# A change to a kernel

A Trainium2 kernel in raw Bass for eight cores. Each change is traced through the code before it is run; then its result is given, and at the end why.

## The inputs

From the reference program:

~~~python
D_MODEL = 1024
BATCH = 8
SEQ = 4096
DEPTH = 2
MLSTM_HEADS = 4
MLSTM_HEAD_DIM = D_MODEL // 8
MLSTM_WIDTH = MLSTM_HEADS * MLSTM_HEAD_DIM
MLSTM_CHUNK = 64
MLA_HEADS = 4
MLA_NOPE_DIM = D_MODEL // 8
MLA_ROPE_DIM = 64
MLA_V_DIM = D_MODEL // 8
MLA_Q_LORA = D_MODEL // 4
MLA_KV_LORA = D_MODEL // 8
MLA_WIDTH = MLA_HEADS * MLA_V_DIM
ROPE_THETA = 10000.0
ATTN_BLOCK = 128
POOL_WINDOWS = (2, 4, 8, 16)
POOL_GROUPS = len(POOL_WINDOWS)
POOL_GROUP_DIM = D_MODEL // POOL_GROUPS
FFN_DIM = ((8 * D_MODEL // 3 + 127) // 128) * 128
CONV_WIDTH = 3
LN_EPS = 1e-5
RMS_EPS = 1e-6
DEEPNORM_ALPHA = (2 * DEPTH) ** 0.25
DEEPNORM_BETA = (8 * DEPTH) ** -0.25
N_EVEN = (DEPTH + 1) // 2
N_ODD = DEPTH // 2
IN_SIZES = (MLSTM_WIDTH, MLSTM_WIDTH, MLSTM_WIDTH, MLSTM_WIDTH, MLSTM_HEADS, MLSTM_HEADS,
            MLA_Q_LORA, MLA_KV_LORA, MLA_ROPE_DIM)
IN_COLS = sum(IN_SIZES)
def setup_inputs(seed: int = 0) -> dict:
    key = jax.random.key(seed)
    ks = jax.random.split(key, 24)
    f32 = jnp.float32
    def nrm(k, shape, scale):
        return jax.random.normal(k, shape, f32) * scale
    x = jax.random.normal(ks[0], (BATCH, SEQ, D_MODEL), f32)
    positions = (jnp.arange(SEQ, dtype=jnp.int32)[None, :]
                 + jax.random.randint(ks[1], (BATCH, 1), 0, 1024, dtype=jnp.int32))
    v_lo = 2 * MLSTM_WIDTH
    even_w_in = nrm(ks[2], (N_EVEN, D_MODEL, IN_COLS), D_MODEL ** -0.5)
    even_w_in = even_w_in.at[..., v_lo:v_lo + MLSTM_WIDTH].multiply(DEEPNORM_BETA)
    even_b_igate = -2.0 + nrm(ks[3], (N_EVEN, MLSTM_HEADS), 0.1)
    even_b_fgate = jnp.linspace(3.0, 6.0, MLSTM_HEADS, dtype=f32)[None] + nrm(ks[4], (N_EVEN, MLSTM_HEADS), 0.1)
    even_mlstm_norm = 1.0 + nrm(ks[5], (N_EVEN, MLSTM_WIDTH), 0.05)
    even_q_norm = 1.0 + nrm(ks[6], (N_EVEN, MLA_Q_LORA), 0.05)
    even_kv_norm = 1.0 + nrm(ks[7], (N_EVEN, MLA_KV_LORA), 0.05)
    even_w_uq = nrm(ks[8], (N_EVEN, MLA_Q_LORA, MLA_HEADS * (MLA_NOPE_DIM + MLA_ROPE_DIM)), MLA_Q_LORA ** -0.5)
    w_ukv = nrm(ks[9], (N_EVEN, MLA_KV_LORA, MLA_HEADS, MLA_NOPE_DIM + MLA_V_DIM), MLA_KV_LORA ** -0.5)
    even_w_ukv = w_ukv.at[..., MLA_NOPE_DIM:].multiply(DEEPNORM_BETA).reshape(N_EVEN, MLA_KV_LORA, -1)
    even_w_out = nrm(ks[10], (N_EVEN, MLSTM_WIDTH + MLA_WIDTH, D_MODEL), DEEPNORM_BETA * (MLSTM_WIDTH + MLA_WIDTH) ** -0.5)
    odd_pool_w = nrm(ks[11], (N_ODD, POOL_GROUPS, POOL_GROUP_DIM, POOL_GROUP_DIM), DEEPNORM_BETA * POOL_GROUP_DIM ** -0.5)
    odd_layer_scale = 1.0 + nrm(ks[12], (N_ODD, D_MODEL), 0.1)
    ffn_w_up = nrm(ks[13], (DEPTH, D_MODEL, 2 * FFN_DIM), DEEPNORM_BETA * D_MODEL ** -0.5)
    ffn_conv_w = nrm(ks[14], (DEPTH, CONV_WIDTH, 2 * FFN_DIM), CONV_WIDTH ** -0.5)
    ffn_conv_b = nrm(ks[15], (DEPTH, 2 * FFN_DIM), 0.02)
    ffn_w_down = nrm(ks[16], (DEPTH, FFN_DIM, D_MODEL), DEEPNORM_BETA * FFN_DIM ** -0.5)
    ln_mix_g = 1.0 + nrm(ks[17], (DEPTH, D_MODEL), 0.05)
    ln_mix_b = nrm(ks[18], (DEPTH, D_MODEL), 0.02)
    ln_ffn_g = 1.0 + nrm(ks[19], (DEPTH, D_MODEL), 0.05)
    ln_ffn_b = nrm(ks[20], (DEPTH, D_MODEL), 0.02)
    return {"x": x, "positions": positions,
            "even_w_in": even_w_in, "even_b_igate": even_b_igate, "even_b_fgate": even_b_fgate,
            "even_mlstm_norm": even_mlstm_norm, "even_q_norm": even_q_norm, "even_kv_norm": even_kv_norm,
            "even_w_uq": even_w_uq, "even_w_ukv": even_w_ukv, "even_w_out": even_w_out,
            "odd_pool_w": odd_pool_w, "odd_layer_scale": odd_layer_scale,
            "ffn_w_up": ffn_w_up, "ffn_conv_w": ffn_conv_w, "ffn_conv_b": ffn_conv_b, "ffn_w_down": ffn_w_down,
            "ln_mix_g": ln_mix_g, "ln_mix_b": ln_mix_b, "ln_ffn_g": ln_ffn_g, "ln_ffn_b": ln_ffn_b}
~~~

## The kernel

This version passes the check below. Parts that the changes do not touch are left out, as marked.

~~~python
import numpy as np
import concourse.bass as bass
import concourse.mybir as mybir
from concourse.bass_utils import run_bass_kernel_spmd
F32 = mybir.dt.float32
BF16 = mybir.dt.bfloat16
I32 = mybir.dt.int32
ALU = mybir.AluOpType
AF = mybir.ActivationFunctionType
AX = mybir.AxisListType
D = 1024
S = 4096
# ... lines 13 to 18 left out
SIZE = {F32: 4, BF16: 2, I32: 4}
# ... lines 20 to 25 left out
class Arena:
# ... lines 27 to 30 left out
    def alloc(self, name, shape, dtype):
        nb = SIZE[dtype]
        for k in shape[1:]:
            nb *= k
        off = (self.off + 31) // 32 * 32
        assert off + nb <= ARENA_HI, ("SBUF overflow", name, off, nb)
        self.off = off + nb
# ... lines 38 to 41 left out
        self.sem = sem
        self.n = 0
    def one(self):
        self.n += 1
        return 1
# ... lines 47 to 57 left out
def interleave(gens):
    gens = [g for g in gens if g is not None]
# ... lines 60 to 68 left out
def mixer_memory(nc, A, ps):
# ... lines 70 to 74 left out
    m.by.update(
# ... lines 76 to 90 left out
        yT=a("yT", [128, 8, 128], BF16), st=a("st", [128, 16], F32), rc=a("rc", [128, 4], F32),
        xr=[a("xr", [128, D], F32) for _ in range(2)])
# ... lines 93 to 102 left out
WIN_GROUPS = ((2048, 2440), (0, 512), (512, 1024), (1024, 2048))
def setup_pool(p, s, own, m, c, prm, load_xb):
# ... lines 105 to 110 left out
    for k, (lo, hi) in enumerate(WIN_GROUPS[0:3]):
        p.dma_start(out=m.win[:, :, lo:hi], in_=w_in_v[:, :, lo:hi]).then_inc(s.win_loaded[k], 16)
# ... lines 113 to 129 left out
    lo, hi = WIN_GROUPS[3]
    for k in range(0, 8, 4):
        p.dma_start(out=m.win[:, k:k + 4, lo:hi], in_=w_in_v[:, k:k + 4, lo:hi]).then_inc(s.win_loaded[3], 16)
# ... lines 133 to 166 left out
def setup_vector(v, s, own, m):
# ... lines 168 to 176 left out
    v.scalar_tensor_tensor(m.ang[:], m.kf[:], -6.28125, m.ang[:], op0=ALU.mult, op1=ALU.add).then_inc(own.sem, own.one())
    v.wait_ge(own.sem, own.n)
    v.scalar_tensor_tensor(m.ang[:], m.kf[:], -float(2 * np.pi - 6.28125), m.ang[:], op0=ALU.mult,
                           op1=ALU.add).then_inc(own.sem, own.one())
    v.wait_ge(own.sem, own.n)
    v.tensor_scalar(m.r2[:], m.ang[:], PI / 2, None, op0=ALU.add).then_inc(own.sem, own.one())
    for r in (m.r2, m.ang):
# ... lines 184 to 186 left out
        v.scalar_tensor_tensor(r[:], m.kf[:], -2 * PI, r[:], op0=ALU.mult, op1=ALU.add).then_inc(own.sem, own.one())
# ... lines 188 to 190 left out
        v.scalar_tensor_tensor(r[:], m.kf[:], 2 * PI, r[:], op0=ALU.mult, op1=ALU.add).then_inc(s.angle_ready, 1)
        v.wait_ge(s.angle_ready, 1 if r is m.r2 else 2)
# ... lines 193 to 314 left out
        bank, q = m.ps[2 + g % 3], m.qT[i % 2]
# ... lines 316 to 487 left out
def mixer_vector(v, s, own, m):
# ... lines 489 to 491 left out
    def project(r, beat):
        t, g, cs = r, m.gA[r % 2], m.cs[r % 2]
        if beat == 0:
# ... lines 495 to 499 left out
            v.tensor_tensor(g[:, 0:8], use_bank(m, r, U_CQ)[:, 0:8], m.bg[:], op=ALU.add).then_inc(s.gates_ready, 1)
        elif beat == 4:
            v.wait_ge(s.cq_squared, t + 1)
            v.tensor_reduce(m.gC[:, 0:1], m.csq[:, 0:256], AX.X, ALU.add).then_inc(own.sem, own.one())
            v.tensor_reduce(m.gC[:, 1:2], m.csq[:, 256:384], AX.X, ALU.add).then_inc(s.cq_sums_ready, 1)
        elif beat == 6:
# ... lines 506 to 508 left out
            v.tensor_tensor(g[:, 20:24], g[:, 0:4], g[:, 12:16], op=ALU.add).then_inc(s.gates_cum_ready, 1)
# ... lines 510 to 536 left out
        elif beat == 16:
# ... lines 538 to 542 left out
            v.tensor_tensor(m.krT[:, t * 128:(t + 1) * 128], m.rk[:, 0, :], m.rk[:, 1, :], op=ALU.add).then_inc(s.kr_ready, 1)
# ... lines 544 to 550 left out
    def remember(r, beat):
# ... lines 552 to 570 left out
        elif beat == 9:
            for h in range(4):
# ... lines 573 to 577 left out
                v.scalar_tensor_tensor(m.U32[:, h, :], m.U32[:, h, :], m.ebt[(u - 1) % 3][:, h:h + 1], o, op0=ALU.mult,
                                       op1=ALU.add).then_inc(s.state_summed, 1)
        elif beat == 10:
            v.wait_ge(s.hm_squared, u + 1)
            v.tensor_reduce(gB[:, 8:12], m.sq[:], AX.X, ALU.add).then_inc(s.hm_sums_ready, 1)
# ... lines 583 to 604 left out
    def map_out(r, beat):
        w = r - 2
        xr, st = m.xr[w % 2], m.st
        if beat in (8, 11):
# ... lines 609 to 612 left out
            v.scalar_tensor_tensor(xr[:, n * 512:(n + 1) * 512], xr[:, n * 512:(n + 1) * 512], ALPHA,
                                   use_bank(m, r, U_W1 if n else U_W0)[:, :], op0=ALU.mult, op1=ALU.add).then_inc(s.mixed_ready, 1)
        elif beat == 12:
# ... lines 616 to 618 left out
            v.bn_stats(st[:, 0:6], xr[:, 0:512]).then_inc(own.sem, own.one())
        elif beat == 13:
            v.bn_stats(st[:, 6:12], xr[:, 512:1024]).then_inc(own.sem, own.one())
            v.wait_ge(own.sem, own.n)
            v.bn_aggr(st[:, 12:14], st[:, 0:12]).then_inc(s.mixed_var_ready, 1)
    def shift(w):
        v.wait_ge(s.mixed_scaled, w + 1)
        xr = m.xr[w % 2]
        v.tensor_tensor(xr[:], xr[:], m.gb[:, 1, :], op=ALU.add).then_inc(s.mixed_normed, 1)
# ... lines 628 to 645 left out
def mixer_scalar(a, s, own, m):
    def exp_scores(i, n):
# ... lines 648 to 652 left out
        a.activation(m.PT[g % 3][:, 0:nn], m.ps[2 + g % 3][:, 0:nn], AF.Exp, scale=ATT_SCALE).then_inc(s.p_ready, 1)
    def project(r, beat):
        t, g = r, m.gA[r % 2]
        if beat == 0:
# ... lines 657 to 660 left out
            a.activation(m.cq32[:], use_bank(m, r, U_CQ)[:, 8:392], AF.Copy).then_inc(s.cq_ready, 1)
            a.activation(g[:, 8:12], g[:, 4:8], AF.Exp, scale=-1.0).then_inc(own.sem, own.one())
            a.wait_ge(own.sem, own.n)
            a.activation(g[:, 8:12], g[:, 8:12], AF.Ln, bias=m.cst[:, 0:1]).then_inc(s.softplus_ready, 1)
        elif beat == 2:
# ... lines 666 to 668 left out
            a.activation(m.qmT[t % 2][:].rearrange("p h t -> p (h t)"), use_bank(m, r, U_QM)[:, :], AF.Copy).then_inc(s.qm_ready, 1)
        elif beat == 4:
# ... lines 671 to 673 left out
            a.activation(m.kmT[:].rearrange("p h t -> p (h t)"), use_bank(m, r, U_KM)[:, :], AF.Copy).then_inc(s.km_ready, 1)
        elif beat == 7:
            a.wait_ge(s.gates_cum_ready, t + 1)
            a.activation(g[:, 24:28], g[:, 20:24], AF.Exp, bias=m.cst[:, 1:2]).then_inc(own.sem, own.one())
            a.activation(g[:, 28:32], g[:, 12:16], AF.Exp, scale=-1.0).then_inc(own.sem, own.one())
            if t >= 2:
                a.wait_ge(s.state_summed, 4 * (t - 1))
            a.activation(m.ebt[t % 3][:], g[:, 16:20], AF.Exp, scale=-1.0).then_inc(s.decay_ready, 1)
        elif beat == 13:
            a.wait_ge(s.qn_summed, t + 1)
            a.activation(m.qT[t % 2][:, 0:4, :].rearrange("p h t -> p (h t)"), use_bank(m, r, U_UQN)[:, :], AF.Copy).then_inc(
                s.qn_ready, 1)
        elif beat == 14:
            a.wait_ge(s.og_summed, t + 1)
            a.activation(m.og[:], use_bank(m, r, U_OG)[:, :], AF.Exp, scale=-1.0).then_inc(s.og_exp_ready, 1)
            a.wait_ge(s.og_exp_ready, t + 1)
            a.activation(m.og[:], m.og[:], AF.Ln, bias=m.cst[:, 0:1]).then_inc(own.sem, own.one())
        elif beat == 15:
            a.wait_ge(own.sem, own.n)
            a.activation(m.og[:], m.og[:], AF.Exp, scale=-1.0).then_inc(s.og_ready, 1)
        elif beat == 17:
# ... lines 695 to 697 left out
            a.activation(m.knT[:, :, t * 128:(t + 1) * 128], use_bank(m, r, U_KN)[:, :].rearrange("p (h t) -> p h t", h=4),
                         AF.Copy).then_inc(s.kn_ready, 1)
    def remember(r, beat):
        u = r - 1
        if beat == 5:
            for j in range(2):
# ... lines 704 to 706 left out
                a.activation(m.Xs[:, 2 * j:2 * j + 2, :].rearrange("p h d -> p (h d)"), use_bank(m, r, U_NUM + j)[:, 0:258],
                             AF.Copy).then_inc(s.mnum_ready, 1)
    def map_out(r, beat):
        w = r - 2
        if beat == 3:
            a.wait_ge(s.y_transposed, w + 1)
            a.activation(m.yT[:].rearrange("p c t -> p (c t)"), bf(use_bank(m, r, U_YT)), AF.Copy).then_inc(s.yT_ready, 1)
        elif beat == 18:
            a.wait_ge(s.mixed_rstd_ready, w + 1)
            xr = m.xr[w % 2]
            a.activation(xr[:], xr[:], AF.Identity, bias=m.st[:, 15:16], scale=m.st[:, 14:15]).then_inc(s.mixed_centred, 1)
# ... lines 718 to 736 left out
def mixer_pool(p, s, own, m, x, bf_weights):
    def project(r, beat):
# ... lines 739 to 748 left out
        elif beat == 5:
# ... lines 750 to 754 left out
            p.tensor_scalar(gC[:, 2:4], gC[:, 2:4], RMS_EPS, None, op0=ALU.add).then_inc(own.sem, own.one())
# ... lines 756 to 769 left out
        elif beat == 17:
# ... lines 771 to 773 left out
            p.tensor_tensor(q[0:64, :, 0, :], m.rq[0:64, 0, :, :], m.rq[0:64, 1, :, :], op=ALU.add).then_inc(own.sem, own.one())
            p.wait_ge(own.sem, own.n)
            p.tensor_tensor(q[64:128, :, 1, :], m.rq[64:128, 0, :, :], m.rq[64:128, 1, :, :], op=ALU.add).then_inc(s.qr_ready, 1)
            p.wait_ge(s.qr_ready, t + 1)
    def remember(r, beat):
# ... lines 779 to 784 left out
        elif beat == 11:
# ... lines 786 to 791 left out
            p.tensor_scalar(gB[:, 16:20], gB[:, 16:20], 1.0 / 128, RMS_EPS, op0=ALU.mult, op1=ALU.add).then_inc(
# ... lines 793 to 805 left out
    def rstd(w):
        st = m.st
        p.wait_ge(s.mixed_var_ready, w + 1)
        p.tensor_scalar(st[:, 14:15], st[:, 13:14], LN_EPS, None, op0=ALU.add).then_inc(own.sem, own.one())
        p.wait_ge(own.sem, own.n)
        p.tensor_tensor(st[:, 14:15], st[:, 14:15], m.cst[:, 2:3], op=ALU.pow).then_inc(own.sem, own.one())
        p.wait_ge(own.sem, own.n)
        p.tensor_tensor(st[:, 15:16], st[:, 12:13], st[:, 14:15], op=ALU.mult).then_inc(own.sem, own.one())
        p.wait_ge(own.sem, own.n)
        p.tensor_scalar(st[:, 15:16], st[:, 15:16], -1.0, None, op0=ALU.mult).then_inc(s.mixed_rstd_ready, 1)
    def scale(w):
        p.wait_ge(s.mixed_centred, w + 1)
        xr = m.xr[w % 2]
        p.tensor_tensor(xr[:], xr[:], m.gb[:, 0, :], op=ALU.mult).then_inc(s.mixed_scaled, 1)
    for r in range(NT + 2):
        u = r - 1
        for beat in range(BEATS):
# ... lines 823 to 828 left out
            if r >= 3 and beat == 0:
                scale(r - 3)
    scale(NT - 1)
    p.wait_ge(s.ffn_weights_cast, 16 * len(bf_weights))
def mixer_sync(q, s, m, x, x1, tab):
# ... lines 834 to 840 left out
    def load_xr(w):
        if w >= 2:
            q.wait_ge(s.mixed_stored[w % 2], 16 * (w // 2))
        q.dma_start(out=m.xr[w % 2][:], in_=x[w * 128:(w + 1) * 128, :]).then_inc(s.xr_loaded[w % 2], 16)
    def store(w):
        q.wait_ge(s.mixed_normed, w + 1)
        q.dma_start(out=x1[w * 128:(w + 1) * 128, :], in_=m.xr[w % 2][:]).then_inc(s.mixed_stored[w % 2], 16)
    load_cs(0)
    load_xr(0)
    load_xr(1)
    for r in range(NT + 2):
        if r + 1 < NT:
            load_cs(r + 1)
        if r >= 3:
            store(r - 3)
            if r - 1 < NT:
                load_xr(r - 1)
    store(NT - 1)
    for b in range(2):
        q.wait_ge(s.mixed_stored[b], 16 * (NT // 2))
TT = 512
NTT = S // TT
TILES = 2 * NTT
# ... lines 864 to 883 stand in the diff
        tt, sl = divmod(g, SLOTS)
        if tt < TILES:
# ... lines 886 to 892 stand in the diff
USE_AT = {u: n for n, u in enumerate(USE_LIST)}
def shared_bank(f, *use):
    return f.ps[BANKS[USE_AT[use] % 4]]
def wait_shared_bank(e, s, *use):
    n = USE_AT[use] - 4
    if n < 0:
        return
    kind, tt, k = USE_LIST[n]
    if kind == "up":
        e.wait_ge(s.conv_summed, tt * 44 + k + 1)
    elif kind == "turn":
        e.wait_ge(s.fxT_ready, 4 * tt + k + 1)
    elif kind == "poolA":
        e.wait_ge(s.pT_ready, 2 * (4 * tt + k) + 1)
    elif kind == "poolB":
        e.wait_ge(s.pT_ready, 2 * (4 * tt + k) + 2)
    elif kind == "mapA":
        e.wait_ge(s.pool_added, 2 * (4 * tt + k) + 1)
    else:
        e.wait_ge(s.pool_added, 2 * (4 * tt + k) + 2)
def trunk_memory(A, ps):
    a = A.alloc
    f = Named(
        ps=ps, wup=a("wup", [128, 8, 2 * FF], BF16), cw=[a("cw", [128, 44, 4], F32) for _ in range(2)],
        gain=[a("gain", [128, D], F32) for _ in range(2)], shift=a("shift", [128, D], F32),
        brow=a("brow", [128, D], BF16), ones=a("onesb", [128, 128], BF16), pw=a("pw", [128, 8, 256], BF16),
        Wc=a("Wc", [128, 4, 128], BF16), Wc0=a("Wc0", [128, 4, 128], BF16), Wp=a("Wp", [128, 4, 128], BF16),
        hT=a("hT", [128, HROWS, TT], BF16), xT=[a("xT", [128, 8, TT], BF16) for _ in range(2)],
# ... lines 921 to 927 stand in the diff
    end = A.off
    A.off = xr0
    f.by.update(stg=a("stg", [128, 8, 256], F32), lsb=a("lsb", [128, D], F32), idf=a("idf", [128, 128], F32),
                tmp=a("tmp", [128, 128], F32), rcn=a("rcn", [128, 128], F32), rci=a("rci", [128, 128], I32),
                brs=a("brs", [128, 512], F32), brm=a("brm", [128, 512], BF16))
    assert A.off <= end
    A.off = end
    return f
def trunk_tensor(e, s, f, c):
    def transposes(tt, k):
        m = 4 * tt + k
        e.wait_ge(s.xbs_loaded[m % 2], 16 * (m // 2 + 1))
        wait_shared_bank(e, s, "turn", tt, k)
        o = bf(shared_bank(f, "turn", tt, k))
        for q in range(8):
            t = e.transpose(o[:, q * 128:(q + 1) * 128], f.xb[m % 2][:, q * 128:(q + 1) * 128], c.ident[:])
        t.then_inc(s.fx_transposed, 1)
    def up(tt, sl):
        j, half = divmod(sl, 2)
        if tt % NTT == 0 and sl % 4 == 0:
            e.wait_ge(s.wup_loaded[j // 2], 64 * (tt // NTT + 1))
        if sl == 0:
            e.wait_ge(s.fxT_ready, 4 * (tt + 1))
        wait_shared_bank(e, s, "up", tt, sl)
        jj = j + 22 * half
        for q in range(8):
            t = e.matmul(shared_bank(f, "up", tt, sl)[:, :], f.wup[:, q, jj * 128:(jj + 1) * 128], f.xT[tt % 2][:, q, :],
                         start=q == 0, stop=q == 7)
        t.then_inc(s.up_summed, 1)
    def down(tt, d):
        n, j = divmod(d, 22)
        g = tt * 22 + d // 2
        if n == 0:
            e.wait_ge(s.h_ready, 22 * tt + j + 1)
        if d % 2 == 0:
            e.wait_ge(s.wd_loaded[g % NWD], 16 * (g // NWD + 1))
        for k in range(4):
            if j == 0 and (tt or n):
                e.wait_ge(s.down_added, 8 * tt + 4 * n + k - 3)
            t = e.matmul(f.ps[3 + k][:, :], f.hT[:, (tt * 22 + j) % HROWS, k * 128:(k + 1) * 128], f.wd[g % NWD][:, d % 2, :],
                         start=j == 0, stop=j == 21)
            if j == 21 and k < 3:
                t.then_inc(s.down_summed, 1)
        t.then_inc(s.down_done, 1)
    def pool(w, k, half):
        B = 4 * w + k
        use = ("poolB" if half else "poolA", w, k)
        wait_shared_bank(e, s, *use)
        e.wait_ge(s.n_ready, B + 1)
        W = f.Wc if B else f.Wc0
        for j in range(4 * half, 4 * half + 4):
            o = shared_bank(f, *use)[:, (j % 4) * 128:(j % 4 + 1) * 128]
            t = e.matmul(o, f.nb[B % 2][:, j * 128:(j + 1) * 128], W[:, j // 2, :], start=True, stop=B == 0)
            if B:
                t = e.matmul(o, f.nb[(B - 1) % 2][:, j * 128:(j + 1) * 128], f.Wp[:, j // 2, :], start=False, stop=True)
        t.then_inc(s.pool_summed, 1)
    def pool_map(w, k, half):
        B = 4 * w + k
        use = ("mapB" if half else "mapA", w, k)
        wait_shared_bank(e, s, *use)
        e.wait_ge(s.pT_ready, 2 * B + 2)
# ... lines 989 to 991 left out
            for q in range(2):
                t = e.matmul(o[:, (g % 2) * 256:(g % 2 + 1) * 256], f.pT[:, 2 * g + q, :], f.pw[:, 2 * g + q, :], start=False,
                             stop=2 * (g % 2) + q == 3)
        t.then_inc(s.pool_mapped, 1)
    for k in range(4):
        transposes(0, k)
    for g in range(PLACES):
        tt, sl = divmod(g, SLOTS)
        if tt < TILES:
            up(tt, sl)
        for t, d in downs_at(g):
            down(t, d)
        if tt + 1 < TILES and sl in TURN_AT:
            transposes(tt + 1, TURN_AT[sl])
        if tt == 1 and sl == 28:
# ... lines 1007 to 1016 stand in the diff
        a.wait_ge(s.fx_transposed, 4 * tt + k + 1)
        a.activation(f.xT[tt % 2][:, :, k * 128:(k + 1) * 128], bf(shared_bank(f, "turn", tt, k)).rearrange("p (c t) -> p c t", c=8),
                     AF.Copy).then_inc(s.fxT_ready, 1)
    def tap2(i):
        tt, sl = divmod(i, 44)
        j, half = divmod(sl, 2)
        jj = j + 22 * half
        p, y, cw = shared_bank(f, "up", tt, sl), f.y[i % NY], f.cw[tt // NTT]
# ... lines 1025 to 1050 stand in the diff
        a.wait_ge(s.pool_summed, 2 * B + half + 1)
        if B:
            a.wait_ge(s.pool_mapped, 2 * B)
        o = shared_bank(f, "poolB" if half else "poolA", w, k)
        a.activation(f.pT[:, 4 * half:4 * half + 4, :].rearrange("p c t -> p (c t)"), o[:, :], AF.Copy).then_inc(s.pT_ready, 1)
    def normalize_pooled(w, k):
        B = 4 * w + k
        z, st = f.xr[B % NXR], f.st2
        a.wait_ge(s.prstd_ready, B + 1)
        a.activation(z[:], z[:], AF.Identity, bias=st[:, B % NXR, 15:16], scale=st[:, B % NXR, 14:15]).then_inc(s.pz_centred, 1)
    a.wait_ge(s.cw_loaded, 32)
    for k in range(4):
        xT_copy(0, k)
    for g in range(PLACES):
        tt, sl = divmod(g, SLOTS)
        i = g - 1
        if 0 <= i < TILES * 44:
            tap2(i)
            if i % 2 == 1:
# ... lines 1070 to 1081 stand in the diff
        tt, sl = divmod(i, 44)
        j, half = divmod(sl, 2)
        jj = j + 22 * half
        y = f.y[i % NY]
# ... lines 1086 to 1099 stand in the diff
        v.wait_ge(s.silu_ready, m + 1)
        v.wait_ge(s.conv_summed, 2 * m + 2)
        if m >= HROWS:
            t, j = divmod(m - HROWS, 22)
            v.wait_ge(s.down_done, 44 * t + 22 + j + 1)
        v.tensor_tensor(f.hT[:, m % HROWS, :], yg[:], yv[:], op=ALU.mult).then_inc(s.h_ready, 1)
    def residual(tt, n, k):
# ... lines 1107 to 1113 stand in the diff
            v.wait_ge(s.down_done, 44 * tt + 22 * (n + 1))
        v.scalar_tensor_tensor(z[:, n * 512:(n + 1) * 512], z[:, n * 512:(n + 1) * 512], ALPHA, f.ps[3 + k][:, :],
                               op0=ALU.mult, op1=ALU.add).then_inc(s.down_added, 1)
    def stats(tt, n, k):
        B = 4 * tt + k
        z, st = f.xr[B % NXR], f.st[:, B % NXR, :]
        if n == 0 and B >= NXR:
            v.wait_ge(s.fz_centred, B - NXR + 1)
        v.wait_ge(s.down_added, 8 * tt + 4 * n + k + 1)
        v.bn_stats(st[:, 6 * n:6 * n + 6], z[:, n * 512:(n + 1) * 512]).then_inc(own.sem, own.one())
        if n:
            v.wait_ge(own.sem, own.n)
            v.bn_aggr(st[:, 12:14], st[:, 0:12]).then_inc(s.fvar_ready, 1)
    def add_pooled(w, k, half):
        B = 4 * w + k
        z = f.xr[B % NXR][:, half * 512:(half + 1) * 512]
        v.wait_ge(s.fz_scaled, B + 1)
        v.wait_ge(s.pool_mapped, 2 * B + half + 1)
        v.tensor_tensor(z, z, shared_bank(f, "mapB" if half else "mapA", w, k)[:, :], op=ALU.add).then_inc(s.pool_added, 1)
    def stats_pooled(w, k, half):
        B = 4 * w + k
        z, st = f.xr[B % NXR], f.st2[:, B % NXR, :]
        if half == 0 and B >= NXR:
            v.wait_ge(s.pz_centred, B - NXR + 1)
        v.wait_ge(s.pool_added, 2 * B + half + 1)
        v.bn_stats(st[:, 6 * half:6 * half + 6], z[:, half * 512:(half + 1) * 512]).then_inc(own.sem, own.one())
        if half:
            v.wait_ge(own.sem, own.n)
            v.bn_aggr(st[:, 12:14], st[:, 0:12]).then_inc(s.pvar_ready, 1)
    def shift(w, k):
        B = 4 * w + k
        z = f.xr[B % NXR]
        if B == 4 * NTT:
            v.wait_ge(s.shift_loaded, 32)
        if w < NTT:
            v.wait_ge(s.pz_scaled, B + 1)
        else:
            v.wait_ge(s.fz_scaled, B + 1)
        v.tensor_tensor(z[:], z[:], f.shift[:], op=ALU.add).then_inc(s.fnormed, 1)
# ... lines 1153 to 1155 left out
    def pool_weight(j):
        if j == 0:
            v.wait_ge(s.stage_loaded, 16 * 4)
# ... lines 1159 to 1173 left out
        v.tensor_copy(row[32:64, :], mid[32:64, :]).then_inc(own.sem, own.one())
        v.wait_ge(own.sem, own.n)
        done = v.tensor_copy(row[64:96, :], r[64:96, :])
        done.then_inc(s.pool_weights_ready if half else own.sem, 1 if half else own.one())
    v.wait_ge(s.cw_loaded, 32)
    for g in range(PLACES):
        tt, sl = divmod(g, SLOTS)
        i = g - 1
        if 0 <= i <= TILES * 44:
            taps_and_gate(i)
        if tt == 0:
            if 8 <= sl < 12:
                window_inverse(sl - 8)
            if 14 <= sl < 22:
                pool_weight(sl - 14)
# ... lines 1189 to 1212 stand in the diff
        if m >= 4 * TILES:
            return
        if m >= 2:
# ... lines 1216 to 1222 stand in the diff
        cwv = f.cw[tt // NTT][:, :, :].rearrange("p (h j) w -> p h j w", h=2)
        halv = f.hal[:, :, :].rearrange("p (h j) w -> p h j w", h=2)
        Hv = f.H[:, :, :].rearrange("p (h j) w -> p h j w", h=2)
# ... lines 1226 to 1242 stand in the diff
        p.tensor_scalar(st[:, 14:15], st[:, 13:14], LN_EPS, None, op0=ALU.add).then_inc(own.sem, own.one())
        p.wait_ge(own.sem, own.n)
        p.tensor_tensor(st[:, 14:15], st[:, 14:15], f.mhalf[:], op=ALU.pow).then_inc(own.sem, own.one())
        p.wait_ge(own.sem, own.n)
        p.tensor_tensor(st[:, 15:16], st[:, 12:13], st[:, 14:15], op=ALU.mult).then_inc(own.sem, own.one())
        p.wait_ge(own.sem, own.n)
        p.tensor_scalar(st[:, 15:16], st[:, 15:16], -1.0, None, op0=ALU.mult).then_inc(done, 1)
    def scale(w, k):
        B = 4 * w + k
        z = f.xr[B % NXR]
        p.wait_ge(s.fz_centred, B + 1)
        if B == 4 * NTT:
            p.wait_ge(s.gain_loaded, 48)
        p.tensor_tensor(z[:], z[:], f.gain[0][:], op=ALU.mult).then_inc(s.fz_scaled, 1)
    def scale_pooled(w, k):
        B = 4 * w + k
        z = f.xr[B % NXR]
        p.wait_ge(s.pz_centred, B + 1)
# ... lines 1261 to 1295 left out
    p.wait_ge(s.cw_loaded, 32)
    halo(0, 0)
    halo(0, 1)
    for m in range(2, 6):
        load(m)
    p.memset(f.idf[:], 1.0).then_inc(own.sem, own.one())
    keep(f.idf[:], [[-1, 128]], 1, 0, ALU.is_equal)
    p.wait_ge(own.sem, own.n)
    for g, w in enumerate(WIN):
        windows(g, w)
    p.wait_ge(s.gain_loaded, 32)
    p.tensor_scalar(f.gain[0][:], f.gain[0][:], ALPHA, None, op0=ALU.mult).then_inc(own.sem, own.one())
    p.wait_ge(own.sem, own.n)
    for g in range(PLACES):
        tt, sl = divmod(g, SLOTS)
        if sl == 0 and 1 <= tt < TILES:
            halo(tt, 1)
        if sl == 24 and tt + 1 < TILES:
# ... lines 1314 to 1328 stand in the diff
    wv = f.wup[:, :, :].rearrange("p c (h j n) -> p c h j n", h=2, j=22)
    for h in range(2):
        q.dma_start(out=wv[:, :, h, j, :], in_=w_up_v[:, :, h, j, :]).then_inc(s.wup_loaded[j // 2], 16)
def trunk_sync(q, s, f, x_in, x_mid, x_out, prm, pool, w_up, wdn):
    wdv = [w.rearrange("(j b p) (n c) -> n j p b c", p=128, b=2, n=2) for w in wdn]
    def load_down(g):
        if g >= NWD:
            q.wait_ge(s.down_done, 2 * (g - NWD) + 2)
        tt, r = divmod(g, 22)
        n, jp = divmod(r, 11)
# ... lines 1339 to 1354 stand in the diff
        load_up(q, s, f, w_up[0], j)
    q.dma_start(out=f.stg[:], in_=pool.pool_w.rearrange("g (cc p) d -> p (g cc) d", p=128)).then_inc(s.stage_loaded, 16)
    q.dma_start(out=f.lsb[:], in_=pool.lscale.partition_broadcast(128)).then_inc(s.stage_loaded, 16)
    q.dma_start(out=f.gcol[:], in_=pool.gcol).then_inc(s.stage_loaded, 16)
    q.dma_start(out=f.shift[:], in_=prm[0].b.partition_broadcast(128)).then_inc(s.stage_loaded, 16)
    q.dma_start(out=f.gain[0][:], in_=prm[0].g.partition_broadcast(128)).then_inc(s.gain_loaded, 16)
    q.dma_start(out=f.gain[1][:], in_=pool.ln_g.partition_broadcast(128)).then_inc(s.gain_loaded, 16)
    for j in range(4, 22):
        load_up(q, s, f, w_up[0], j)
    for g in range(NWD):
        load_down(g)
    q.wait_ge(s.windows_ready, 4)
    q.wait_ge(s.pool_weights_ready, 2)
    q.dma_start(out=f.shift[:], in_=pool.ln_b.partition_broadcast(128)).then_inc(s.shift_loaded, 16)
    q.wait_ge(s.shift_loaded, 16)
    for B in range(NXR):
        load_x(B)
    for g in range(26, PLACES):
        tt, sl = divmod(g, SLOTS)
        for t, d in downs_at(g - 1):
            if d % 2 == 1 and t * 22 + d // 2 + NWD < TILES * 22:
                load_down(t * 22 + d // 2 + NWD)
        if tt == NTT - 1 and sl % 2 == 0 and sl:
            q.wait_ge(s.up_summed, g)
            load_up(q, s, f, w_up[1], sl // 2 - 1)
# ... lines 1380 to 1398 stand in the diff
xb_loaded*2 cs_loaded*2 x_transposed xT_ready qm_summed qm_ready km_summed km_ready kr_summed kr_turned kr_ready ktok_summed
ktok_ready vm_summed og_summed og_exp_ready og_ready og_gain_ready cq_summed cq_ready cq_squared cq_sums_ready gates_ready
softplus_ready gates_summed gates_copied gates_cum_ready decay_ready cq_rms_ready cqn_ready cq_transposed cqT_ready qn_summed
qn_ready qr_summed qr_turned qr_ready kn_summed kn_ready v_summed v_ready
mscores_summed ascore_ready vscaled_ready vscale_ready mnum_summed mnum_ready kv_summed state_summed state_ready den_ready
# ... lines 1404 to 1412 stand in the diff
    def ein(name, shape, dtype=F32):
        return nc.dram_tensor(name, list(shape), dtype, kind="ExternalInput").ap()
    def scratch(name, shape, dtype=F32):
        return nc.dram_tensor(name, list(shape), dtype, kind="Internal").ap()
    x = ein("x", [S, D])
    prmA = Named(pos=ein("pos", [S], I32), w_in=ein("w_in", [D, 2504]), bgate=ein("bgate", [8]), mnorm=ein("mnorm", [512]),
                 qnorm=ein("qnorm", [128, 2]), kvnorm=ein("kvnorm", [128, 1]), w_uq=ein("w_uq", [256, 768]),
                 w_ukv=ein("w_ukv", [128, 1024]), w_out=ein("w_out", [D, D]), rope_freq=ein("rope_freq", [128, 1]),
                 ln_g=ein("ln_mix_g0", [D]), ln_b=ein("ln_mix_b0", [D]))
    ffn = [Named(w_up=ein("w_up%d" % l, [D, 2 * FF]), cwb=ein("cwb%d" % l, [128, 44, 4]), w_dn=ein("w_dn%d" % l, [FF, D]),
                 g=ein("ln_ffn_g%d" % l, [D]), b=ein("ln_ffn_b%d" % l, [D])) for l in range(2)]
    prmC = Named(pool_w=ein("pool_w", [4, 256, 256]), gcol=ein("gcol", [128, 8]), lscale=ein("lscale", [D]), ln_g=ein("ln_mix_g1", [D]),
                 ln_b=ein("ln_mix_b1", [D]))
    out = nc.dram_tensor("out", [S, D], F32, kind="ExternalOutput").ap()
    x1, x3 = (scratch("x%d" % k, [S, D]) for k in (1, 3))
# ... lines 1428 to 1516 left out
~~~

## The check

Each version is built for the chip and then run in the instruction-level simulator with its race detector on. The run must end, and the outputs must be finite and agree with the reference within bounds. A version can fail by a data race, a semaphore race, a deadlock, NaN or inf, wrong values, a read of memory that it has not written, or a refusal by the build. The simulator fills memory that was never written with NaN and refuses most reads of bytes that still belong to an earlier tile.

## Change 1, to the kernel above

~~~diff
--- before.py
+++ after.py
@@ -864,20 +864,28 @@
 SLOTS = 44
 NWD = 4
 NY = 4
-NXR = 6
-HROWS = 27
+NXR = 7
+HROWS = 25
 DOWN_PLACE = {j: 26 + j for j in range(22)}
 DOWN_PLACE.update({22 + j: 51 + j * 16 // 22 for j in range(22)})
-TURN_AT = {22: 0, 27: 1, 32: 2, 37: 3}
+STATS, RSTD, HALF, NORM, SCALE, POOL, TURNED, MAP, ADD, STATS2, RSTD2, NORM2, SCALE2, SHIFT, STORE, RELOAD = (
+    25, 26, 27, 28, 29, 29, 30, 33, 34, 37, 38, 40, 41, 45, 45, 47)
+LAST_NORM, LAST_SCALE, LAST_SHIFT, LAST_STORE, LAST_RELOAD = 27, 28, 30, 31, 33
+TURN_AT = {15: 0, 19: 1, 25: 2, 32: 3}
 BANKS = (0, 1, 2, 7)
 PLACES = SLOTS * (TILES + 1)
 def downs_at(g):
     tt, sl = divmod(g, SLOTS)
     return [(t, d) for t in (tt - 1, tt) if 0 <= t < TILES for d in range(44) if SLOTS * t + DOWN_PLACE[d] == g]
 def step_at(g, first, tiles):
+    gap = 7 if tiles is POOLED else 3
     w, r = divmod(g - SLOTS - first, SLOTS)
-    return [(w, r // 3)] if r % 3 == 0 and r < 12 and w in tiles else []
-ALL, POOLED, LAST = range(TILES), range(NTT), range(NTT, TILES)
+    return [(w, r // gap)] if r % gap == 0 and r < 4 * gap and w in tiles else []
+def loaded(B):
+    return 32 * (B // NXR) + 16
+def stored(B):
+    return 32 * (B // NXR) + 32
+POOLED, LAST = range(NTT), range(NTT, TILES)
 def bank_uses():
     uses = [("turn", 0, k) for k in range(4)]
     for g in range(PLACES):
@@ -886,7 +894,7 @@
             uses.append(("up", tt, sl))
         if tt + 1 < TILES and sl in TURN_AT:
             uses.append(("turn", tt + 1, TURN_AT[sl]))
-        for kind, first in (("mapA", 31), ("mapB", 32), ("poolA", 28), ("poolB", 29)):
+        for kind, first in (("mapA", MAP), ("mapB", MAP + 2), ("poolA", POOL), ("poolB", POOL + 2)):
             uses += [(kind, w, k) for w, k in step_at(g, first, POOLED)]
     return uses
 USE_LIST = bank_uses()
@@ -921,7 +929,7 @@
         wd=[a("wd", [128, 2, 512], BF16) for _ in range(NWD)], xb=[a("xb", [128, D], BF16) for _ in range(2)],
         y=[a("y", [128, TT], F32) for _ in range(NY)], nb=[a("nb", [128, D], BF16) for _ in range(2)],
         pT=a("pT", [128, 8, 128], BF16), hal=a("hal", [128, 44, 2], F32), H=a("H", [128, 44, 2], F32),
-        ht=a("ht", [128, 3, 2, 11], F32), st=a("st", [128, NXR, 16], F32), st2=a("st2", [128, NXR, 16], F32),
+        ht=a("ht", [128, 2, 11], F32), st=a("st", [128, NXR, 16], F32), st2=a("st2", [128, NXR, 16], F32),
         mhalf=a("mhalf", [128, 1], F32), gcol=a("gcol", [128, 8], F32))
     xr0 = A.off
     f.by["xr"] = [a("xr", [128, D], F32) for _ in range(NXR)]
@@ -1007,10 +1015,10 @@
             e.wait_ge(s.windows_ready, 4)
             e.wait_ge(s.pool_weights_ready, 2)
         for half in range(2):
-            for w, k in step_at(g, 31 + half, POOLED):
+            for w, k in step_at(g, MAP + 2 * half, POOLED):
                 pool_map(w, k, half)
         for half in range(2):
-            for w, k in step_at(g, 28 + half, POOLED):
+            for w, k in step_at(g, POOL + 2 * half, POOLED):
                 pool(w, k, half)
 def trunk_scalar(a, s, f):
     def xT_copy(tt, k):
@@ -1025,26 +1033,32 @@
         if sl in (0, 22):
             a.wait_ge(s.halo_taken, 2 * tt + 1 + sl // 22)
         a.wait_ge(s.up_summed, i + 1)
-        a.activation(f.hal[:, jj, :], p[:, TT - 2:TT], AF.Copy)
         if i >= NY:
             a.wait_ge(s.h_ready, (i - NY) // 2 + 1)
-        for q in range(2):
-            a.activation(y[:, q:q + 1], p[:, q:q + 1], AF.Identity, bias=f.H[:, jj, q:q + 1], scale=cw[:, jj, 2:3])
-        a.activation(y[:, 2:TT], p[:, 2:TT], AF.Identity, bias=cw[:, jj, 3:4], scale=cw[:, jj, 2:3]).then_inc(s.tap2_ready, 1)
+        a.activation(f.hal[:, jj, :], p[:, TT - 2:TT], AF.Copy)
+        a.activation(y[:], p[:, :], AF.Identity, bias=cw[:, jj, 3:4], scale=cw[:, jj, 2:3]).then_inc(s.tap2_ready, 1)
+        a.wait_ge(s.tap2_ready, i + 1)
+        a.activation(y[:, 0:1], y[:, 0:1], AF.Identity, bias=f.H[:, jj, 0:1])
+        a.activation(y[:, 1:2], y[:, 1:2], AF.Identity, bias=f.H[:, jj, 1:2]).then_inc(s.edges_ready, 1)
     def silu(i):
         y = f.y[i % NY]
         a.wait_ge(s.conv_summed, i + 1)
         a.activation(y[:], y[:], AF.Silu).then_inc(s.silu_ready, 1)
+    def normalize_half(w, k):
+        B = 4 * w + k
+        st = f.st
+        a.wait_ge(s.frstd_ready, B + 1)
+        if B:
+            a.wait_ge(s.pool_summed, 2 * B)
+        a.activation(f.nb[B % 2][:], f.xr[B % NXR][:], AF.Identity, bias=st[:, B % NXR, 15:16], scale=st[:, B % NXR, 14:15]).then_inc(
+            s.n_ready, 1)
     def normalize(w, k):
         B = 4 * w + k
         z, st = f.xr[B % NXR], f.st
-        a.wait_ge(s.frstd_ready, B + 1)
         if w < NTT:
-            if B:
-                a.wait_ge(s.pool_summed, 2 * B)
-            a.activation(f.nb[B % 2][:], z[:], AF.Identity, bias=st[:, B % NXR, 15:16], scale=st[:, B % NXR, 14:15]).then_inc(
-                s.n_ready, 1)
             a.wait_ge(s.n_ready, B + 1)
+        else:
+            a.wait_ge(s.frstd_ready, B + 1)
         a.activation(z[:], z[:], AF.Identity, bias=st[:, B % NXR, 15:16], scale=st[:, B % NXR, 14:15]).then_inc(s.fz_centred, 1)
     def pT_copy(w, k, half):
         B = 4 * w + k
@@ -1070,12 +1084,14 @@
                 silu(i - 1)
         if tt + 1 < TILES and sl - 1 in TURN_AT:
             xT_copy(tt + 1, TURN_AT[sl - 1])
-        for w, k in step_at(g, 27, ALL):
+        for w, k in step_at(g, HALF, POOLED):
+            normalize_half(w, k)
+        for w, k in step_at(g, NORM, POOLED) + step_at(g, LAST_NORM, LAST):
             normalize(w, k)
         for half in range(2):
-            for w, k in step_at(g, 29 + half, POOLED):
+            for w, k in step_at(g, TURNED + 2 * half, POOLED):
                 pT_copy(w, k, half)
-        for w, k in step_at(g, 36, POOLED):
+        for w, k in step_at(g, NORM2, POOLED):
             normalize_pooled(w, k)
 def trunk_vector(v, s, own, f):
     def taps_and_gate(i):
@@ -1086,14 +1102,15 @@
         if i < TILES * 44:
             p, cw = shared_bank(f, "up", tt, sl), f.cw[tt // NTT]
             v.wait_ge(s.tap2_ready, i + 1)
-            v.scalar_tensor_tensor(y[:, 1:TT], p[:, 0:TT - 1], cw[:, jj, 1:2], y[:, 1:TT], op0=ALU.mult, op1=ALU.add).then_inc(
+            v.scalar_tensor_tensor(y[:, 2:TT], p[:, 0:TT - 2], cw[:, jj, 0:1], y[:, 2:TT], op0=ALU.mult, op1=ALU.add).then_inc(
                 own.sem, own.one())
-            tap1 = own.n
+            tap0 = own.n
         if i % 2 == 0 and i >= 2:
             gate(i // 2 - 1)
         if i < TILES * 44:
-            v.wait_ge(own.sem, tap1)
-            v.scalar_tensor_tensor(y[:, 2:TT], p[:, 0:TT - 2], cw[:, jj, 0:1], y[:, 2:TT], op0=ALU.mult, op1=ALU.add).then_inc(
+            v.wait_ge(s.edges_ready, i + 1)
+            v.wait_ge(own.sem, tap0)
+            v.scalar_tensor_tensor(y[:, 1:TT], p[:, 0:TT - 1], cw[:, jj, 1:2], y[:, 1:TT], op0=ALU.mult, op1=ALU.add).then_inc(
                 s.conv_summed, 1)
     def gate(m):
         yg, yv = f.y[(2 * m) % NY], f.y[(2 * m + 1) % NY]
@@ -1107,7 +1124,7 @@
         B = 4 * tt + k
         z = f.xr[B % NXR]
         if n == 0:
-            v.wait_ge(s.fx_loaded[B % NXR], 16 * (B // NXR + 1))
+            v.wait_ge(s.xr_moved[B % NXR], loaded(B))
         if k < 3:
             v.wait_ge(s.down_summed, 6 * tt + 3 * n + k + 1)
         else:
@@ -1189,24 +1206,23 @@
             if sl in (24, 28):
                 shift_rows((sl - 24) // 4)
         if tt >= 1:
-            if sl in (4, 5):
-                residual(tt - 1, 0, 2 * sl - 8)
-                residual(tt - 1, 0, 2 * sl - 7)
-            if sl in (7, 9, 11, 13):
-                stats(tt - 1, 0, (sl - 7) // 2)
-            if sl in (23, 24):
-                residual(tt - 1, 1, 2 * sl - 46)
-                residual(tt - 1, 1, 2 * sl - 45)
-        for w, k in step_at(g, 25, ALL):
+            if 4 <= sl < 8:
+                residual(tt - 1, 0, sl - 4)
+            if sl in (9, 10, 11, 12):
+                stats(tt - 1, 0, sl - 9)
+            if 23 <= sl < 27:
+                residual(tt - 1, 1, sl - 23)
+        for w, k in step_at(g, STATS, POOLED) + step_at(g, STATS, LAST):
             stats(w, 1, k)
         for half in range(2):
-            for w, k in step_at(g, 32 + half, POOLED):
+            for w, k in step_at(g, ADD + 2 * half, POOLED):
                 add_pooled(w, k, half)
-            for w, k in step_at(g, 33 + half, POOLED):
-                stats_pooled(w, k, half)
-        for w, k in step_at(g, 38, POOLED):
+        for w, k in step_at(g, STATS2, POOLED):
+            stats_pooled(w, k, 0)
+            stats_pooled(w, k, 1)
+        for w, k in step_at(g, SHIFT, POOLED):
             shift(w, k)
-        for w, k in step_at(g, 30, LAST):
+        for w, k in step_at(g, LAST_SHIFT, LAST):
             shift(w, k)
 def trunk_pool(p, s, own, f, x_in, x_mid):
     def load(m):
@@ -1216,7 +1232,7 @@
             p.wait_ge(s.fx_transposed, m - 1)
         L, b = divmod(m, 4 * NTT)
         if L:
-            p.wait_ge(s.fout_stored[b % NXR], 16 * (b // NXR + 1))
+            p.wait_ge(s.xr_moved[b % NXR], stored(b))
         p.dma_start(out=f.xb[m % 2][:], in_=(x_mid if L else x_in)[b * 128:(b + 1) * 128, :]).then_inc(s.xbs_loaded[m % 2], 16)
     def halo(tt, b):
         lo, hi = 11 * b, 11 * b + 11
@@ -1226,17 +1242,13 @@
         if tt:
             p.wait_ge(s.conv_summed, (tt - 1) * 44 + 22 * (b + 1))
         if tt % NTT == 0:
-            p.tensor_copy(Hv[:, :, lo:hi, 0], cwv[:, :, lo:hi, 3]).then_inc(own.sem, own.one())
-            p.tensor_copy(Hv[:, :, lo:hi, 1], cwv[:, :, lo:hi, 3]).then_inc(s.halo_taken, 1)
+            p.memset(Hv[:, :, lo:hi, :], 0.0).then_inc(s.halo_taken, 1)
         else:
-            p.tensor_tensor(f.ht[:, 0, :, :], halv[:, :, lo:hi, 1], cwv[:, :, lo:hi, 1], op=ALU.mult).then_inc(own.sem, own.one())
-            p.tensor_tensor(f.ht[:, 1, :, :], halv[:, :, lo:hi, 0], cwv[:, :, lo:hi, 0], op=ALU.mult).then_inc(own.sem, own.one())
-            p.tensor_tensor(f.ht[:, 2, :, :], halv[:, :, lo:hi, 1], cwv[:, :, lo:hi, 0], op=ALU.mult).then_inc(own.sem, own.one())
+            p.tensor_tensor(Hv[:, :, lo:hi, 0], halv[:, :, lo:hi, 1], cwv[:, :, lo:hi, 1], op=ALU.mult).then_inc(own.sem, own.one())
+            p.tensor_tensor(f.ht[:, :, :], halv[:, :, lo:hi, 0], cwv[:, :, lo:hi, 0], op=ALU.mult).then_inc(own.sem, own.one())
+            p.tensor_tensor(Hv[:, :, lo:hi, 1], halv[:, :, lo:hi, 1], cwv[:, :, lo:hi, 0], op=ALU.mult).then_inc(own.sem, own.one())
             p.wait_ge(own.sem, own.n)
-            p.tensor_tensor(f.ht[:, 0, :, :], f.ht[:, 0, :, :], f.ht[:, 1, :, :], op=ALU.add).then_inc(own.sem, own.one())
-            p.tensor_tensor(Hv[:, :, lo:hi, 1], f.ht[:, 2, :, :], cwv[:, :, lo:hi, 3], op=ALU.add).then_inc(own.sem, own.one())
-            p.wait_ge(own.sem, own.n)
-            p.tensor_tensor(Hv[:, :, lo:hi, 0], f.ht[:, 0, :, :], cwv[:, :, lo:hi, 3], op=ALU.add).then_inc(s.halo_taken, 1)
+            p.tensor_tensor(Hv[:, :, lo:hi, 0], Hv[:, :, lo:hi, 0], f.ht[:, :, :], op=ALU.add).then_inc(s.halo_taken, 1)
         p.wait_ge(s.halo_taken, 2 * tt + b + 1)
     def rstd(st, ready, value, done):
         p.wait_ge(ready, value)
@@ -1314,15 +1326,15 @@
             halo(tt + 1, 0)
         if sl - 1 in TURN_AT:
             load(4 * tt + TURN_AT[sl - 1] + 6)
-        for w, k in step_at(g, 26, ALL):
+        for w, k in step_at(g, RSTD, POOLED) + step_at(g, RSTD, LAST):
             B = 4 * w + k
             rstd(f.st[:, B % NXR, :], s.fvar_ready, B + 1, s.frstd_ready)
-        for w, k in step_at(g, 28, ALL):
+        for w, k in step_at(g, SCALE, POOLED) + step_at(g, LAST_SCALE, LAST):
             scale(w, k)
-        for w, k in step_at(g, 35, POOLED):
+        for w, k in step_at(g, RSTD2, POOLED):
             B = 4 * w + k
             rstd(f.st2[:, B % NXR, :], s.pvar_ready, B + 1, s.prstd_ready)
-        for w, k in step_at(g, 37, POOLED):
+        for w, k in step_at(g, SCALE2, POOLED):
             scale_pooled(w, k)
 def load_up(q, s, f, w_up, j):
     w_up_v = w_up.rearrange("(c p) (h j n) -> p c h j n", p=128, h=2, j=22)
@@ -1339,16 +1351,16 @@
         q.dma_start(out=f.wd[g % NWD][:], in_=wdv[tt // NTT][n, jp]).then_inc(s.wd_loaded[g % NWD], 16)
     def load_x(B):
         if B >= NXR:
-            q.wait_ge(s.fout_stored[B % NXR], 16 * (B // NXR))
+            q.wait_ge(s.xr_moved[B % NXR], stored(B - NXR))
         L, b = divmod(B, 4 * NTT)
         if L:
-            q.wait_ge(s.fout_stored[b % NXR], 16 * (b // NXR + 1))
-        q.dma_start(out=f.xr[B % NXR][:], in_=(x_mid if L else x_in)[b * 128:(b + 1) * 128, :]).then_inc(s.fx_loaded[B % NXR], 16)
+            q.wait_ge(s.xr_moved[b % NXR], stored(b))
+        q.dma_start(out=f.xr[B % NXR][:], in_=(x_mid if L else x_in)[b * 128:(b + 1) * 128, :]).then_inc(s.xr_moved[B % NXR], 16)
     def store(B):
         L, b = divmod(B, 4 * NTT)
         q.wait_ge(s.fnormed, B + 1)
         q.dma_start(out=(x_out if L else x_mid)[b * 128:(b + 1) * 128, :], in_=f.xr[B % NXR][:]).then_inc(
-            s.fout_stored[B % NXR], 16)
+            s.xr_moved[B % NXR], 16)
     for l in range(2):
         q.dma_start(out=f.cw[l][:], in_=prm[l].cwb).then_inc(s.cw_loaded, 16)
     for j in range(4):
@@ -1380,19 +1392,19 @@
         if tt == NTT and sl == 0:
             q.wait_ge(s.up_summed, g)
             load_up(q, s, f, w_up[1], 21)
-        for w, k in step_at(g, 39, POOLED) + step_at(g, 31, LAST):
+        for w, k in step_at(g, STORE, POOLED) + step_at(g, LAST_STORE, LAST):
             store(4 * w + k)
-        for w, k in step_at(g, 41, POOLED) + step_at(g, 33, LAST):
+        for w, k in step_at(g, RELOAD, POOLED) + step_at(g, LAST_RELOAD, LAST):
             if 4 * w + k + NXR < 4 * TILES:
                 load_x(4 * w + k + NXR)
-        if tt == NTT and sl == 40:
+        if tt == NTT + 1 and sl == 12:
             q.wait_ge(s.fz_scaled, 4 * NTT)
             q.dma_start(out=f.gain[0][:], in_=prm[1].g.partition_broadcast(128)).then_inc(s.gain_loaded, 16)
-        if tt == NTT + 1 and sl == 6:
+        if tt == NTT + 1 and sl == 24:
             q.wait_ge(s.fnormed, 4 * NTT)
             q.dma_start(out=f.shift[:], in_=prm[1].b.partition_broadcast(128)).then_inc(s.shift_loaded, 16)
     for k in range(NXR):
-        q.wait_ge(s.fout_stored[k], 16 * ((4 * TILES - k + NXR - 1) // NXR))
+        q.wait_ge(s.xr_moved[k], 32 * ((4 * TILES - k + NXR - 1) // NXR))
 SEMAPHORES = """phase_met own_vector own_scalar own_pool
 ident_made consts_made win_loaded*4 wout_loaded rope_weights_staged weights_scaled mixer_consts_loaded
 pos_loaded angle_ready rope_made rope_stored
@@ -1404,9 +1416,9 @@
 hm_squared hm_sums_ready hm_rms_ready hm_ready
 xr_loaded*2 scores_summed p_ready pv_summed att_ready y_transposed yT_ready wout_summed mixed_ready mixed_var_ready
 mixed_rstd_ready mixed_centred mixed_scaled mixed_normed mixed_stored*2 ffn_weights_cast
-wup_loaded*11 wd_loaded*4 up_summed halo_taken tap2_ready conv_summed silu_ready h_ready cw_loaded gain_loaded shift_loaded
-stage_loaded fx_loaded*6 xbs_loaded*2 down_summed down_done down_added fvar_ready frstd_ready fz_centred fz_scaled fnormed
-fout_stored*6 fx_transposed fxT_ready n_ready pool_summed pT_ready pool_mapped pool_added pvar_ready prstd_ready pz_centred
+wup_loaded*11 wd_loaded*4 up_summed halo_taken tap2_ready edges_ready conv_summed silu_ready h_ready cw_loaded gain_loaded shift_loaded
+stage_loaded xr_moved*7 xbs_loaded*2 down_summed down_done down_added fvar_ready frstd_ready fz_centred fz_scaled fnormed
+fx_transposed fxT_ready n_ready pool_summed pT_ready pool_mapped pool_added pvar_ready prstd_ready pz_centred
 pz_scaled windows_ready window_count_ready window_inverse_ready pool_weights_ready"""
 def build_full():
     nc = bass.Bass("TRN2", target_bir_lowering=False)
~~~

### Trace

1. The diff, hunk by hunk.
- Constants: `NXR` 7, `HROWS` 25, named stage offsets, `TURN_AT` 15/19/25/32, a pooled gap of 7, `loaded`/`stored`; `ALL` goes.
- `bank_uses`: map at 33/35, pool at 29/31, order of kinds kept.
- `ht` becomes [128,2,11].
- Tensor: pool and map places.
- Scalar: one full-width `y` pass, then two edge passes and `edges_ready`; `normalize_half` split from `normalize`; stage places.
- Vector: tap 0 first over 2:TT, tap 1 last; residuals one per slot; stage places.
- Pool: `halo` no longer adds the bias; `xr_moved` wait; stage places.
- Sync: one `xr_moved[7]` for loads and stores; gain and shift reloads later; final waits.
- Semaphore list: `edges_ready` and `xr_moved*7` in, `fx_loaded*6` and `fout_stored*6` out, net four fewer.

2. Space in bytes per partition. FF=2816, so wup 90112, cw 1408, gain 8192, shift 4096, brow 2048, ones 256, pw 4096, Wc/Wc0/Wp 3072: 113280. hT 25600, xT 16384, wd 8192, xb 4096, y 8192, nb 4096, pT 2048: 181888. hal+H 704, ht 88 padded to 96, st+st2 896, mhalf and gcol 64: 183648. xr 7·4096=28672: 212320. The Trainium skill gives about 208 KiB usable, about 212,800, leaving about 500. The old sum was 210320, so growth is 2000. `ARENA_HI` and the arena offset at entry are left out; `c.ident` alone would take 256. No overflow is shown, but this margin stays as a risk. The overlay is 17408 ≤ 28672, and seven `load_x` calls still follow `q.wait_ge(s.pool_weights_ready, 2)`.

3. Names. Sixteen stage names meet sixteen values. `step_at` reads `POOLED` only when called, after its definition. For pooled w,k the place is 44(w+1)+first+7k. First trip: STATS 69, HALF 71, POOL 73/75, MAP 77/79, SHIFT 89, RELOAD 91. For k=3, SHIFT is slot 22 of the tile after and RELOAD slot 24. The last block w=15,k=3 has its reload place at 704+33+9=746 < 748, so no step falls off the loop.

4. Convolution values. The full pass gives y=w2·p+bias. Edges add H0 and H1; tap 0 adds w0·p[t-2] to columns 2 up; tap 1 adds w1·p[t-1] to columns 1 up. H0 is now hal1·w1+hal0·w0 and H1 is hal1·w0, with no bias. y[0] and y[1] therefore hold three taps and the bias exactly once. At tt=0 and 8 the memset makes H zero, while the bias still comes from `cw[:, jj, 3:4]`. Values agree.

5. Does vector race the edge passes? After `tap2_ready` vector writes y[2:TT]; scalar writes y[0:1] and y[1:2]: disjoint. Tap 1 touches y[1], but only after `v.wait_ge(s.edges_ready, i + 1)`. Scalar itself waits `tap2_ready` i+1 before rereading y. The first edge write has no increment; ScalarE is strict FIFO by the Trainium skill's PSUM page, the second edge pass carries the increment, and no edge pass reads another's bytes. The gate reads y[0] of both halves after vector has passed those edge waits. The edge passes do not read PSUM, so scalar has left the up bank when vector enters it. Reuse of y at i≥4 waits `h_ready` (i-4)//2+1, the gate that read that slot.

6. Halo. Three products write Hv0, ht and Hv1, disjoint; `p.wait_ge(own.sem, own.n)` precedes the in-place add that increments `halo_taken`. Old H readers: `conv_summed` now follows `edges_ready`, and `halo` waits `conv_summed` (tt-1)*44+22(b+1). hal is rewritten only after scalar's `halo_taken` wait at sl 0 or 22. The shorter ht is safe because each halo ends on its own `halo_taken`.

7. Can `xr_moved` be met by the wrong increment? For slot 0: load 0 takes it to 16, residual waits 16, store 0 waits `fnormed` 1 and takes it to 32, load 7 waits 32, then 48, 64. A store waits on `fnormed`, which descends from the residual that waited for the load, so only one DMA per slot is in flight. The Trainium skill's DMA page warns about two DMAs in flight sharing a semaphore; that does not occur. Pool's `stored(b)` is reached by store b's full increment before the next load may issue. Middle: m=32 loads at tt=6 and needs block 0, stored at place 89. Last: slot 0 has blocks 0..63 step 7, ten, and (64+6)//7=10; slot 1 has nine, 69//7=9.

8. Are buffers back in time? Block 4w+7 (k=3 of tile w+1) reloads at 44(w+2)+3; its residual is at 44(w+2)+7, after SHIFT and STORE of block 4w at slot 1. Other k reload a good while earlier. Block 35 reloads at slot 3 of place row 9 and is used at slot 7. No inversion.

9. Shared banks. Extras fall in slots 1,3,5,6,8,10,12,15,19,25,29,31,32,33,35,36,38,40,42,43: never two in one slot. So at most two uses per place, and use n-4 lies at least two places back, released one place after it. Crowded stretch: up31, poolB31, up32, turn32, up33, mapA33; mapA33 waits `pT_ready` of poolB31, copied at scalar 32; up35 waits turn32, copied at 33; up36 waits mapA33, added at vector 34. Tensor's order up, turn, map halves, pool halves matches the list.

10. Could tensor and vector lock over the down banks? down(tt,22) at slot 7 waits residual k=3, now vector slot 7; that residual waits down places ending at slot 3. Likewise down(tt,0) at 26 waits residual(…,1,3) at vector 26, which waits downs ended at slot 22. Before these, vector's taps need only up(g-1). h rows: gate m=22t+j+25 is at place 44t+2j+53; its row's second-half down is at 44t+51+16j//22, always earlier. down j=21 at 47 waits the gate at 45. No cycle.

11. Pooled chain. `normalize_half` writes nb[B%2] after `pool_summed` 2B, so both readers of that buffer, B-2 and B-1's pools, are done. `normalize` overwrites z after `n_ready` B+1, with the half pass already complete; n_ready itself follows `frstd_ready`. pT half 0 waits `pool_mapped` 2B, done at 28+7k against 30+7k. LAST blocks take `frstd_ready` directly. st and st2 reuse waits `fz_centred` and `pz_centred` B-6, block B-7, matching `NXR`=7.

12. Gain and shift. Block 31 scales at row 9 slot 6; reload at 12 waits `fz_scaled` 32; block 32 scales at 28 with `gain_loaded` 48. Block 31 shifts at 22; shift reload at 24 waits `fnormed` 32; block 32 shifts at 30 with `shift_loaded` 32. xb loads: slot 16 loads the block transposed at 25, slot 20 the one at 32; `fx_transposed` m-1 protects the buffer.

13. Weighing: no fault follows from the printed lines. The riskiest new access is tap 1 over y[1:TT] beside scalar's edge writes, closed by `v.wait_ge(s.edges_ready, i + 1)`. What remains is the margin of about 500 bytes under an unseen limit, a possible build refusal. The forecast is a pass.

Verdict before the run: it passes the check (chance of passing: 85 in 100).

### Result

The version passed the check. It also gave the right result on a Trainium2 chip.

## Why change 1 passed

A near version failed with a data race:

~~~text
PsumBankConflict: PSUM bank conflict (core 0): DVE READ(psb0) and the earlier Activation READ(psb0) both use PSUM bank 0, partitions 0-31, and nothing orders them: the earlier instruction is Activation instruction #1130 and engine DVE is only synchronized with Activation instructions through #1127.
Prior Instruction I-29678 : ACT Activation out=[dt.float32@hal_100_142_set:[[88, 128], [1, 2]]] in=[dt.float32@psb0_set+510:[[512, 128], [1, 2]], 0, 1, 0] func=ActivationFunctionType.Copy  update:S[edges_ready]++1
[cut]
~~~

From that version to this one (the hunks that bear on the fault; 2 others are left out):

~~~diff
--- before.py
+++ after.py
@@ -1036,8 +1036,9 @@
         if i >= NY:
             a.wait_ge(s.h_ready, (i - NY) // 2 + 1)
-        a.activation(y[:, 2:TT], p[:, 2:TT], AF.Identity, bias=cw[:, jj, 3:4], scale=cw[:, jj, 2:3]).then_inc(s.tap2_ready, 1)
-        for q in range(2):
-            a.activation(y[:, q:q + 1], p[:, q:q + 1], AF.Identity, bias=f.H[:, jj, q:q + 1], scale=cw[:, jj, 2:3])
-        a.activation(f.hal[:, jj, :], p[:, TT - 2:TT], AF.Copy).then_inc(s.edges_ready, 1)
+        a.activation(f.hal[:, jj, :], p[:, TT - 2:TT], AF.Copy)
+        a.activation(y[:], p[:, :], AF.Identity, bias=cw[:, jj, 3:4], scale=cw[:, jj, 2:3]).then_inc(s.tap2_ready, 1)
+        a.wait_ge(s.tap2_ready, i + 1)
+        a.activation(y[:, 0:1], y[:, 0:1], AF.Identity, bias=f.H[:, jj, 0:1])
+        a.activation(y[:, 1:2], y[:, 1:2], AF.Identity, bias=f.H[:, jj, 1:2]).then_inc(s.edges_ready, 1)
     def silu(i):
         y = f.y[i % NY]
~~~

The place that could break most easily is the PSUM bank of an `up` result, which scalar and vector both read. Vector enters it after `v.wait_ge(s.tap2_ready, i + 1)`. Here every scalar read of `p` is the `hal` copy or the full pass over `p[:, :]`, and the pass carries `tap2_ready`. The `hal` copy stands before it on ScalarE, which the Trainium skill's PSUM page calls strict FIFO. The edge passes that follow read `y` and `f.H`, not PSUM.

The near version put `tap2_ready` on `y[:, 2:TT]`, then read `p` three more times: two edges, and the `hal` copy that carried `edges_ready`. The message fits: DVE is synchronized through #1127, likely the `y[:, 2:TT]` pass, and the conflicting read is #1130, the `hal` copy, three later. The DVE instruction is cut off; likely it is tap 0, the first vector read of the bank after that wait.

The rule is in the message and in the skill's PSUM page: two engines' accesses to one bank and quadrant must be ordered, reads against reads included. The kernel before change 1 kept it too, since `hal` and both edges came before the increment.

The trace in hindsight. The forecast was right. Step 5 decided it: "The edge passes do not read PSUM, so scalar has left the up bank when vector enters it". It did not name the `hal` copy, the read that failed in the near version, nor that it stands before the pass carrying `tap2_ready`. Step 13 named the overlap on `y` as riskiest instead.

Step 2 is false in "The old sum was 210320, so growth is 2000": the old `ht` of 264 bytes is padded to 288, so the sum was 210336 and growth 1984. The new 212320 recounts. That step left `ARENA_HI` and the start offset open, as their lines are left out; the build's acceptance settles that doubt.

Step 11's "done at 28+7k against 30+7k" holds for k from 1 to 3 only. For k=0, block B-1 is k=3 of the tile before, and its second map half is at slot 12, earlier still, so the conclusion stands.

To carry over. When a two-engine chain is split by a new semaphore, list every read of the shared PSUM bank by the first engine and check that each comes at or before the increment the second engine waits for, since two reads also conflict.
